# A change to a kernel

A Trainium2 kernel in Tile. Each change is traced through the code before it is run; then its result is given, and at the end why.

## The inputs

From the reference program:

~~~python
D_MODEL = 1024
BATCH = 1
SEQ = 512
DEPTH = 2
GRID_W = 64
CTX_LEN = 256
MIX_WIDTH = D_MODEL
RET_WIDTH = MIX_WIDTH // 2
POOL_WIDTH = MIX_WIDTH - RET_WIDTH
RET_HEADS = 4
RET_HEAD_DIM = RET_WIDTH // RET_HEADS
RET_CHUNK = 128
POOL_WINDOWS = (2, 4, 8, 16)
POOL_GROUPS = len(POOL_WINDOWS)
POOL_GROUP_DIM = POOL_WIDTH // POOL_GROUPS
IN_PROJ_WIDTH = 4 * RET_WIDTH + POOL_WIDTH
IN_PROJ_SPLITS = (RET_WIDTH, 2 * RET_WIDTH, 3 * RET_WIDTH, 4 * RET_WIDTH)
N_GROUPS = 4
EXPERTS_PER_GROUP = 8
N_EXPERTS = N_GROUPS * EXPERTS_PER_GROUP
TOP_K = 2
EXPERT_FF = D_MODEL // 2
MOE_BLOCK = 128
ROPE_BASE = 10000.0
NORM_EPS = 1e-6
kernel_name = "hybrid_retention_pool_hmoe_dit"
_drawn_inputs = setup_inputs
def setup_inputs(seed: int = 0) -> dict:
    key = jax.random.key(seed)
    ks = jax.random.split(key, 24)
    f32 = jnp.float32
    def nrm(k, shape, scale):
        return jax.random.normal(k, shape, f32) * scale
    gamma0 = 1.0 - 2.0 ** (-5.0 - np.arange(RET_HEADS, dtype=np.float32))
    logit0 = jnp.asarray(np.log(gamma0 / (1.0 - gamma0)), f32)
    return {
        "x": nrm(ks[0], (BATCH, SEQ, D_MODEL), 1.0),
        "c": nrm(ks[1], (BATCH, D_MODEL), 1.0),
        "ctx": nrm(ks[2], (BATCH, CTX_LEN, D_MODEL), 1.0),
        "c_ctx": nrm(ks[3], (D_MODEL,), 1.0),
        "ada_w": nrm(ks[4], (DEPTH, D_MODEL, 6 * D_MODEL), 0.5 * D_MODEL ** -0.5),
        "ada_b": nrm(ks[5], (DEPTH, 6 * D_MODEL), 0.02),
        "norm1_g": 1.0 + nrm(ks[6], (DEPTH, D_MODEL), 0.1),
        "w_in": nrm(ks[7], (DEPTH, D_MODEL, IN_PROJ_WIDTH), D_MODEL ** -0.5),
        "decay_fwd": logit0[None, :] + nrm(ks[8], (DEPTH, RET_HEADS), 0.05),
        "decay_bwd": logit0[None, :] + nrm(ks[9], (DEPTH, RET_HEADS), 0.05),
        "pool_w": nrm(ks[10], (DEPTH, POOL_GROUPS, POOL_GROUP_DIM, POOL_GROUP_DIM), POOL_GROUP_DIM ** -0.5),
        "pool_scale": 1.0 + nrm(ks[11], (DEPTH, POOL_WIDTH), 0.1),
        "w_out": nrm(ks[12], (DEPTH, MIX_WIDTH, D_MODEL), MIX_WIDTH ** -0.5),
        "norm2_g": 1.0 + nrm(ks[13], (DEPTH, D_MODEL), 0.1),
        "router_g_w": nrm(ks[14], (DEPTH, D_MODEL, N_GROUPS), D_MODEL ** -0.5),
        "router_g_b": nrm(ks[15], (DEPTH, N_GROUPS), 0.01),
        "router_e_w": nrm(ks[16], (DEPTH, D_MODEL, N_EXPERTS), D_MODEL ** -0.5),
        "router_e_b": nrm(ks[17], (DEPTH, N_EXPERTS), 0.01),
        "exp_w_gate": nrm(ks[18], (DEPTH, N_EXPERTS, D_MODEL, EXPERT_FF), D_MODEL ** -0.5),
        "exp_w_up": nrm(ks[19], (DEPTH, N_EXPERTS, D_MODEL, EXPERT_FF), D_MODEL ** -0.5),
        "exp_w_down": nrm(ks[20], (DEPTH, N_EXPERTS, EXPERT_FF, D_MODEL), EXPERT_FF ** -0.5),
        "final_norm_g": 1.0 + nrm(ks[21], (D_MODEL,), 0.1),
    }
def setup_inputs(seed=0):
    import zlib
    import numpy as np
    out = dict(_drawn_inputs(seed))
    spreads = {}
    factors = {'router_g_b': 32.017, 'router_e_b': 6.64}
    for name, (base, spread) in spreads.items():
        noise = np.random.default_rng([zlib.crc32(name.encode()), seed]).standard_normal(out[name].shape)
        drawn = base * np.exp(spread * noise) if base else spread * noise
        out[name] = __import__('jax').numpy.asarray(drawn.astype(out[name].dtype))
    for name, factor in factors.items():
        out[name] = (out[name] * factor).astype(out[name].dtype)
    return out
~~~

## The kernel

This version passes the check below. Parts that the changes do not touch are left out, as marked.

~~~python
import math
from contextlib import ExitStack
import concourse.bass as bass
import concourse.tile as tile
from concourse import mybir
from concourse._compat import with_exitstack
F32 = mybir.dt.float32
F16 = mybir.dt.float16
BF16 = mybir.dt.bfloat16
I32 = mybir.dt.int32
U32 = mybir.dt.uint32
AF = mybir.ActivationFunctionType
ALU = mybir.AluOpType
AX = mybir.AxisListType
ET = mybir.EngineType
D = 1024
NLAT = 512
NCTX = 256
DEPTH = 2
H = 4
KC = 8
NE = 32
FF = 512
CAP = 96
WS = 64.0
IWS = 1.0 / WS
VS = 1024.0
EPS = 1e-6
KSC = 128.0 ** -0.5
# ... lines 30 to 36 stand in the diff
@with_exitstack
def kernel_body(ctx: ExitStack, tc: tile.TileContext, a: dict, out: bass.AP):
    nc = tc.nc
    pc = ctx.enter_context(tc.tile_pool(name="const", bufs=1))
    pg = ctx.enter_context(tc.tile_pool(name="g", bufs=NG))
    prw = ctx.enter_context(tc.tile_pool(name="r", bufs=NR))
    pw = ctx.enter_context(tc.tile_pool(name="w", bufs=10))
    ps_ = ctx.enter_context(tc.tile_pool(name="s", bufs=6))
    pp = ctx.enter_context(tc.tile_pool(name="p", bufs=8, space=bass.MemoryType.PSUM))
    pd = ctx.enter_context(tc.tile_pool(name="d", bufs=1, space=bass.MemoryType.DRAM))
    ctx.enter_context(tc.manual_schedule())
    def G(shape, dt, name):
        return pg.tile(shape, dt, name=name, tag="G")
    def R(shape, dt, name):
        return prw.tile(shape, dt, name=name, tag="R")
    def W(shape, dt, name="wt"):
        return pw.tile(shape, dt, name=name, tag="W")
    def S(shape, dt=F32, name="st"):
        return ps_.tile(shape, dt, name=name, tag="S")
    def P(shape, name="pt"):
        return pp.tile(shape, F32, name=name, tag="P")
# ... lines 58 to 63 stand in the diff
            return ("ada", l, s, c), a["ada0"][l, c], [128, 4, 512]
        return ("ada", l, s, c), a["ada_w"][l, :, 2048:4096].rearrange("(p c) f -> p c f", c=KC)[:, c, :], [128, 2048]
    def mod_item(l, sec, q):
        return ("mod", l, sec, q), a["ada_w"][l, :, sec * D:(sec + 1) * D].rearrange(
            "(p c) f -> p c f", c=KC)[:, 2 * q:2 * q + 2, :], [128, 2, D]
    def win_item(l, g, hf):
        return ("win", l, g, hf), a["w_in"][l, g, hf * 512:(hf + 1) * 512, :].rearrange(
            "(c p) f -> p c f", p=128), [128, 4, 512]
    def wout_item(l, n, hf):
        return ("wout", l, n, hf), a["w_out"][l, hf * 512:(hf + 1) * 512, n * 512:(n + 1) * 512].rearrange(
            "(c p) f -> p c f", p=128), [128, 4, 512]
    def exp_item(l, e, m, hf):
        if m < 2:
            src = a[("exp_w_gate", "exp_w_up")[m]][l, e, hf * 512:(hf + 1) * 512, :].rearrange(
                "(p c) f -> p c f", c=4)
            return ("exp", l, e, m, hf), src, [128, 4, 512]
        src = a["exp_w_down"][l, e, hf * 256:(hf + 1) * 256, :].rearrange("(c p) f -> p c f", p=128)
        return ("exp", l, e, m, hf), src, [128, 2, 1024]
# ... lines 82 to 92 left out
    for l in range(DEPTH):
        if l:
            items += [win_item(l, g, hf) for g in (4, 0) for hf in range(2)]
        else:
            for n in (0, 1, "w0", 2, 3, "w1", 4, 5, 6, 7):
                items.append(win_item(0, 4, int(n[1])) if isinstance(n, str) else ada_item(0, 0, n))
        for n in range(20):
            mi, sub = divmod(n, 4)
            if sub < 2 and l <= mi < 4:
                items.append(win_item(l, MATS[mi + 1], sub))
            if mi == 4 and sub >= 2:
# ... lines 104 to 112 stand in the diff
        while st["nl"] < len(items) and st["nl"] - st["ng"] < st["depth"]:
            key, src, shape = items[st["nl"]]
            t = R(shape, F32, "raw")
            nc.sync.dma_start(out=t, in_=src)
            raws[key] = t
            st["nl"] += 1
    def get(*key):
        assert items[st["ng"]][0] == key, (items[st["ng"]][0], key)
        if key not in raws:
            st["depth"] = max(st["depth"], 1)
            pump()
        t = raws.pop(key)
        st["ng"] += 1
        return t
# ... lines 127 to 156 left out
    tokv = cslice(6)
# ... lines 158 to 169 left out
    A.activation(sel[:, :, 0:2], cv, AF.Silu)
    ones_c = pc.tile([128, 1], F32, name="ones_c")
    V.memset(ones_c, 1.0 / 128.0)
    mhalf = pc.tile([128, 8], F32, name="mhalf")
    V.memset(mhalf, -0.5)
    ones32 = pc.tile([128, 32], F32, name="ones32")
    V.memset(ones32, 1.0)
    ones16 = pc.tile([128, 128], F16, name="ones16")
# ... lines 178 to 184 stand in the diff
    lg = pc.tile([128, 16], F32, name="lg")
    nlg = pc.tile([128, 16], F32, name="nlg")
    lg128 = pc.tile([128, 16], F32, name="lg128")
    cdec = pc.tile([128, 16], F32, name="cdec")
    kdec = pc.tile([128, 16], F32, name="kdec")
    def decay_tables():
        lgx = pc.tile([128, 4, 16], F32, name="lgx")
        u, z, z2, acc = (lgx[:, i, :] for i in range(4))
        V.tensor_scalar(u, dec, -1.0, None, op0=ALU.mult)
        V.tensor_tensor(u, u, dec, op=ALU.max)
        A.activation(u, u, AF.Exp, scale=-1.0)
        V.tensor_scalar(z, u, 2.0, None, op0=ALU.add)
        V.reciprocal(z, z)
        V.tensor_tensor(z, z, u, op=ALU.mult)
        V.tensor_tensor(z2, z, z, op=ALU.mult)
# ... lines 200 to 205 left out
        V.tensor_tensor(acc, acc, z, op=ALU.mult)
        V.tensor_scalar(lg, dec, 0.0, None, op0=ALU.min)
        V.scalar_tensor_tensor(lg, acc, -2.0, lg, op0=ALU.mult, op1=ALU.add)
        V.tensor_scalar(nlg, lg, -1.0, None, op0=ALU.mult)
        V.tensor_scalar(lg128, lg, 128.0, None, op0=ALU.mult)
# ... lines 211 to 217 left out
    def ada_chunk(l, s, c):
# ... lines 219 to 221 left out
        pt = adaps[l, s]
        raw = get("ada", l, s, c)
# ... lines 224 to 239 left out
        V.tensor_tensor(bt, pt, bt, op=ALU.add)
# ... lines 241 to 252 left out
    def mod_chunk(l, sec, q):
        nv = 2 if l == 0 or sec < 2 else 1
        raw = get("mod", l, sec, q)
# ... lines 256 to 277 left out
    def mod_sums(keep=0):
        while len(mod_done) > keep:
            l, sec, nv = mod_done.pop(0)
# ... lines 281 to 324 left out
    def mod_rows(l, sec, nv=2, tmp_=True):
        t = (R if tmp_ else G)([128, nv, D], F32, "modrow")
        nc.scalar.dma_start(out=t, in_=modr[l][sec, 0:nv].unsqueeze(0).to_broadcast([128, nv, D]))
        return t
# ... lines 329 to 333 left out
        A.activation(sq, xin, AF.Square, accum_out=ss)
# ... lines 335 to 338 left out
        A.activation(hi, t, AF.Copy, scale=WS)
        V.scalar_tensor_tensor(lo, t, WS, hi, op0=ALU.mult, op1=ALU.subtract)
    convs = {}
    def conv_w(kind, l, g, hf):
        if hf == 0:
            convs[kind, l, g] = (G([128, KC, 512], F16, "whi"), G([128, KC, 512], F16, "wlo"))
        hi, lo = convs[kind, l, g]
        t = get(kind, l, g, hf)
        conv_half(t, hi[:, 4 * hf:4 * hf + 4, :], lo[:, 4 * hf:4 * hf + 4, :])
        pump()
    def mm3(o, lh, ll, rh, rl, first, last):
        T.matmul(o, lhsT=lh, rhs=rh, start=first, stop=False)
        T.matmul(o, lhsT=lh, rhs=rl, start=False, stop=False)
        T.matmul(o, lhsT=ll, rhs=rh, start=False, stop=last)
    def split(hi, lo, src, eng=None):
        A.activation(hi, src, AF.Copy)
        (eng or V).tensor_tensor(lo, src, hi, op=ALU.subtract)
    SEGS = ((0, 0, 4), (1, 4, 2))
    def x_transpose(xtiles, v, chunks, dst):
        nt = SEGS[v][2]
        pts = [P([128, 512], "xT") for _ in chunks]
# ... lines 360 to 363 left out
        for pt, c in zip(pts, chunks):
# ... lines 365 to 368 left out
    def mod_flush(keep=0):
        while len(mod_pend) > keep:
            lo, tmp, hi, eng = mod_pend.pop(0)
            eng.tensor_tensor(lo, tmp, hi, op=ALU.subtract)
    def modulate(l, hT, src, v, c, in_sbuf):
# ... lines 374 to 377 left out
        hi = hTh[:, c, :] if v == 0 else hTc[:, 0, c, :]
        lo = hTl[:, c, :] if v == 0 else hTc[:, 1, c, :]
        if in_sbuf:
            V.tensor_scalar(src, src, sc, sh, op0=ALU.mult, op1=ALU.add)
            A.activation(hi, src, AF.Copy)
            tmp = src
        else:
            tmp = W([128, 512], F32, "hmod")[:, :n]
# ... lines 386 to 389 left out
    def x_transpose_mod(l, xtiles, hT, v, chunks=range(KC)):
        nt = SEGS[v][2]
        gs_ = 4 if v == 0 else 2
        for c0 in chunks[::gs_]:
            pts = [P([128, 512], "xT") for _ in range(gs_)]
# ... lines 395 to 409 left out
        (eng or V).tensor_scalar(late[0], late[0], late[1], None, op0=ALU.mult)
    def proj_T(hT, wt, col, do_ctx=True, do_lat=True):
        hTh, hTl, hTc = hT
        hi, lo = wt
        sl = slice(col * 128, (col + 1) * 128)
# ... lines 415 to 424 left out
    def pool_lat(hT, wt, pls, chunks, groups=range(4)):
        hi, lo = wt
        for c in chunks:
            for g in groups:
                sl = slice(g * 128, (g + 1) * 128)
# ... lines 430 to 432 left out
        hi, lo = wt
        sl = slice(256, 384)
        for t0, nt in ((0, 4), (4, 2)):
# ... lines 436 to 468 left out
        A.activation(qf, iot, AF.Exp, scale=lg[:, kf:kf + 1], bias=lg[:, kf:kf + 1])
        A.activation(qb, iot, AF.Exp, scale=nlg[:, kb:kb + 1], bias=lg128[:, kb:kb + 1])
        V.tensor_tensor(dm, dm, ident, op=ALU.add)
# ... lines 472 to 476 left out
        for t0, nt in ((0, 4), (4, 2)):
# ... lines 478 to 489 left out
        for dst, k_, t in ((pA[:, 0], f, 4), (pA[:, 1], b, 5), (pA[:, 2], f, 5), (pA[:, 3], b, 4),
                           (pB[:, 0], f, 0), (pC[:, 0], b, 3), (pB[:, 1], f, 1), (pC[:, 1], b, 2),
                           (pB[:, 2], f, 2), (pC[:, 2], b, 1)):
            T.matmul(dst, lhsT=k_[:, t, :], rhs=vt[:, t, :], start=True, stop=True)
        V.tensor_copy(sg_[:, 0:2], pA[:, 0:2])
        add = [(pA[:, 2], pA[:, 3])] + [(pB[:, i], pC[:, i]) for i in range(3)]
# ... lines 496 to 500 left out
    def ret_scores(job):
# ... lines 502 to 504 left out
        for t0, nt in job["segs"]:
            pst = P([128, 4, 128], "pS")
            for i in range(nt):
                sl = slice((t0 + i) * 128, (t0 + i + 1) * 128)
# ... lines 509 to 512 left out
        for d, t0, nt in ((0, 0, 4), (1, 0, 4), (0, 5, 1), (1, 4, 1)):
            if t0 >= 4 and len(job["segs"]) < 2:
                continue
            sl = slice(t0 * 128, (t0 + nt) * 128)
            Q.tensor_tensor(r3(rt1[:, d, sl]), r3(qt[:, sl]), dtb[:, 1 + d:2 + d].to_broadcast([128, nt, 128]),
                            op=ALU.mult)
    def ret_o(job):
        vt, gt, rt1, sg_ = job["vt"], job["gt"], job["rt1"], job["st"]
        job["sq"], job["og"] = [], []
        for (t0, nt), sw in zip(job["segs"], job["sw"]):
            po = P([128, 512], "po")
            for i in range(nt):
                t = t0 + i
                sl = slice(t * 128, (t + 1) * 128)
# ... lines 527 to 541 left out
    def ret_mean(job):
        job["rs"] = []
        pm = P([128, 512], "pm")
        for (t0, nt), sq in zip(job["segs"], job["sq"]):
# ... lines 546 to 548 left out
        nt = sum(n for _, n in job["segs"])
        rs = S([128, 6], F32, "rs4")
# ... lines 551 to 553 left out
    def ret_out(job):
        rs = job["rs"]
        for (t0, nt), og in zip(job["segs"], job["og"]):
# ... lines 557 to 563 left out
    def pool_front(l, g, pl, pcx):
        w = WINS[g]
        nt = 808 if pcx is not None else 528
# ... lines 567 to 580 left out
        lo_, hi_ = 1, nt
        k_ = 2
        while k_ < w:
            d = k_ // 2
            lo_, hi_ = lo_ + d, hi_ - d
# ... lines 586 to 597 left out
    def pool_mm(pf, mix, pwt):
        l, g, cur, streams = pf
        for o, n, _, t0 in streams:
            pq = P([128, 512], "pq")
            T.matmul(pq[:, :n], lhsT=pwt[:, g, :], rhs=cur[:, o:o + n], start=True, stop=True)
            tmp = W([128, 512], F32, "pqs")
# ... lines 604 to 682 left out
    def out_and_route(l, mix, job, nt):
        mh, ml, mc = mix
        nv = 2 if nt > 4 else 1
        wts = [convs.pop(("wout", l, 0))]
        rt = Route(l, nt)
        h2 = []
# ... lines 689 to 712 left out
        def resid(i, n, eng):
# ... lines 714 to 716 left out
            tmp = W([128, 512], F32, "ytmp")
            V.tensor_tensor(tmp, pyt, rows[0][:, v, n * 512:(n + 1) * 512], op=ALU.mult)
            eng.tensor_tensor(xx[:, n * 512:(n + 1) * 512], xx[:, n * 512:(n + 1) * 512], tmp, op=ALU.add)
        def norm2(i, last):
# ... lines 721 to 723 left out
            if i % 2 == 0:
                h2.append(G([128, 2, 2, D], F16, f"h2_{i // 2}"))
            ht = h2[i // 2]
            for n in range(2):
                sl = slice(n * 512, (n + 1) * 512)
                hf_ = W([128, 512], F32, "h2f")
                xs_ = xx[:, sl].rearrange("q (p c) -> q c p", c=4)
# ... lines 731 to 737 stand in the diff
                    V.scalar_tensor_tensor(hv, xs_, ss, rows[1 + v][:, 1, sl].rearrange("q (c p) -> q c p", c=4),
                                           op0=ALU.mult, op1=ALU.mult)
                    (V if last else Q).tensor_tensor(hf_, hf_, rows[1 + v][:, 0, sl], op=ALU.add)
                hi, lo = ht[:, 0, i % 2, sl], ht[:, 1, i % 2, sl]
                A.activation(hi, hf_, AF.Copy)
# ... lines 743 to 748 stand in the diff
            nc.scalar.dma_start(out=xs[l][i * 128:(i + 1) * 128, :], in_=xx)
        def rt_tr(i, qs):
            for q in qs:
                pt = P([128, 4, 128], "h2p")
                for m in range(4):
                    c = 4 * q + m
                    T.transpose(pt[:, m, :], XS[i // 2][:, i % 2, c * 128:(c + 1) * 128], ident)
                hb = W([128, 512], F32, "h2T")
                A.copy(hb, pt.rearrange("p m n -> p (m n)"))
# ... lines 758 to 772 left out
        lows = []
# ... lines 774 to 825 left out
        for i in range(nt):
# ... lines 827 to 847 left out
            elif i:
                rt_mm(i - 1, lastt)
                if not lastt:
                    rt.choose(i - 1)
            if lastt:
                y_mm(i, 1, (4, 5), False)
                rt_tr(i, (0,))
                y_mm(i, 1, (6, 7), True)
            else:
                y_mm(i, 1, parts[1][1], True)
# ... lines 858 to 863 stand in the diff
                rt_logits(i - 1)
                rt.choose(i - 1)
                break
            square(i)
            if i == 0:
                conv_e(l, 0, 0, 1)
            if i >= nt - 3:
                conv_e(l, 0, 1, i - (nt - 3))
            if i % 2 == 0 and i and nt > i + 2:
                load_x(i // 2 + 1)
        st["depth"] = NR
# ... lines 875 to 880 stand in the diff
        pe = W([128, nt, CAP], F16, "pe")
        rt.choose(i, [lambda j=j: make_sel(pe, rt.posm[:, :, 0:1], (j,), V) for j in range(i)])
        g0 = gather_first(h2, pe, nt, range(2))
        low = norm2(i, True)
# ... lines 885 to 890 stand in the diff
    class Route:
        def __init__(self, l, nt):
            self.nt = nt
            self.tmp = G([128, nt, 232], F32, "rtmp")
            self.L = self.tmp[:, :, 0:40]
            V.memset(self.L[:, :, 36:40], -1e30)
            self.ix = W([128, nt, 16], U32, "rix")
            self.oh = W([128, nt, 32], F16, "roh")
# ... lines 899 to 904 stand in the diff
            g8, e8, em, pen, o1 = t[:, 40:48], t[:, 48:56], t[:, 56:88], t[:, 88:120], t[:, 120:152]
            gf, ef = t[:, 216:217], t[:, 217:219]
            between = list(between)
            def gap():
                if between:
                    between.pop(0)()
# ... lines 911 to 924 left out
            V.tensor_scalar(o1, iot32, ef[:, 0:1], None, op0=ALU.is_equal)
            V.scalar_tensor_tensor(self.oh[:, i], iot32, ef[:, 1:2], o1, op0=ALU.is_equal, op1=ALU.add)
        def positions(self, i0, i1):
            nt, oh = i1 - i0, self.oh
            pos = P([128, 512], "pos")[:, 0:nt * 32].rearrange("p (t e) -> p t e", e=32)
            for i in range(i0, i1):
                for j in range(i + 1):
# ... lines 932 to 937 stand in the diff
            gs, w1, w2, ex = (tmp[:, :, 220 + i] for i in range(4))
            def bc(x, n=32):
                return x.unsqueeze(2).to_broadcast([128, nt, n])
            V.tensor_tensor(g0, self.L[:, :, 32:36], bc(tmp[:, :, 40], 4), op=ALU.subtract)
# ... lines 942 to 948 stand in the diff
            V.reciprocal(gs, gs)
# ... lines 950 to 963 stand in the diff
            for j in range(nt):
                T.matmul(cnt, lhsT=ones16, rhs=self.oh[:, j, :], start=(j == 0), stop=(j == nt - 1))
            ov = self.ov
            nb, cu, cv_ = ov[:, 0], ov[:, 1], ov[:, 2]
            V.tensor_copy(cv_, cnt)
            V.tensor_scalar(nb, cv_, float(CAP), None, op0=ALU.is_gt)
            m = 2
            while m * CAP < nt * 128:
                V.scalar_tensor_tensor(nb, cv_, float(m * CAP), nb, op0=ALU.is_gt, op1=ALU.add)
                m += 1
            src, dst = nb, cu
            for k_ in (1, 2, 4, 8, 16):
                V.tensor_copy(dst[:, 0:k_], src[:, 0:k_])
                V.tensor_tensor(dst[:, k_:], src[:, k_:], src[:, 0:32 - k_], op=ALU.add)
                src, dst = dst, (cv_ if dst is cu else cu)
            self.nb, self.cum = nb, src
            V.tensor_copy(self.novi, src[0:1, 31:32])
    def make_sel(dst, posb, tiles, eng=None):
        for i in tiles:
            (eng or Q).tensor_scalar(dst[:, i, :], iot1, posb[:, i, :], None, op0=ALU.is_equal)
    def gather_mm(h2, pe, nt, tiles, pts):
        for k, pt in pts:
            q, r = divmod(k, 2)
            for m in range(4):
                c = 4 * q + m
                for i in tiles:
                    T.matmul(pt[:, m, :], lhsT=h2[i // 2][:, r, i % 2, c * 128:(c + 1) * 128],
                             rhs=pe[:, i, :], start=False, stop=(i == nt - 1 and m == 3))
# ... lines 992 to 999 stand in the diff
        gather_mm(h2, pe, nt, (nt - 1,), pts)
        xh = W([128, KC, CAP], F16, "xh")
        xl = W([128, KC, CAP], F16, "xl")
# ... lines 1003 to 1023 stand in the diff
        for i in range(nt):
            T.matmul(pv[0:CAP, 0:4], lhsT=pe[:, i, :], rhs=v4e(i), start=(i == 0), stop=(i == nt - 1))
        sv = S([128, 8], F32, "sv")
        si = S([128, 1], I32, "si")
        V.tensor_copy(sv[0:CAP, 0:1], pv[0:CAP, 0:1])
        V.tensor_reduce(sv[0:CAP, 1:2], pv[0:CAP, 1:4], axis=AX.X, op=ALU.add)
# ... lines 1030 to 1038 stand in the diff
        xh, xl = xe
        for f in range(4):
            sl = slice(f * 128, (f + 1) * 128)
            for c in range(KC):
                mm3(out_ps[:, f, :], hi[:, c, sl], lo[:, c, sl], xh[:, c, :], xl[:, c, :], c == 0, c == KC - 1)
    def act_gate(pg_):
# ... lines 1045 to 1077 stand in the diff
            yn = yt[0:CAP, n * 512:(n + 1) * 512]
            eng.tensor_tensor(yn, yn, gs[n], op=ALU.mult)
# ... lines 1080 to 1091 stand in the diff
        hi, lo = convs[l, e, m]
        t = get("exp", l, e, m, hf)
        k_ = 4 if m < 2 else 2
        conv_half(t, hi[:, k_ * hf:k_ * hf + k_, :], lo[:, k_ * hf:k_ * hf + k_, :])
        pump()
    def conv_hi(l, e, m, hf):
        k_ = 4 if m < 2 else 2
        sl = slice(k_ * hf, k_ * hf + k_)
        hi, lo = convs[l, e, m]
        t = get("exp", l, e, m, hf)
        A.activation(hi[:, sl, :], t, AF.Copy, scale=WS)
        return lo[:, sl, :], t, hi[:, sl, :]
    def conv_lo(low):
        lo, t, hi = low
        V.scalar_tensor_tensor(lo, t, WS, hi, op0=ALU.mult, op1=ALU.subtract)
        pump()
# ... lines 1108 to 1123 stand in the diff
            nov = vals[0]
            bc = pc.tile([128, 6], F32, name=f"bc{l}")
            eix = pc.tile([1, 1], I32, name=f"eix{l}")
            V.memset(bc[:, 0:1], -1.0)
            with tc.If(nov > 0):
                with tc.For_i(0, nov) as _i:
                    V.tensor_scalar(bc[:, 0:1], bc[:, 0:1], 1.0, None, op0=ALU.add)
                    cmp, eq = rt.ov[:, 3], rt.ov[:, 4]
                    V.tensor_scalar(cmp, rt.cum, bc[:, 0:1], None, op0=ALU.is_le)
# ... lines 1133 to 1145 left out
                    pb, vf = wt[:, 256:256 + nt].unsqueeze(2), wt[:, 264:264 + nt]
                    V.tensor_tensor(pm, posm, eqb, op=ALU.mult)
                    V.tensor_reduce(pb[:, :, 0], pm, axis=AX.X, op=ALU.add)
                    V.tensor_scalar(pb[:, :, 0], pb[:, :, 0], bc[:, 3:4], None, op0=ALU.subtract)
                    vb = W([128, nt, 4], F16, "vb2")
                    for q in range(4):
                        V.tensor_tensor(pm, v4[:, :, :, q], eqb, op=ALU.mult)
                        V.tensor_reduce(vf, pm, axis=AX.X, op=ALU.add)
# ... lines 1154 to 1161 stand in the diff
                        hi, lo = (w.rearrange("p (c n) -> p c n", c=KC if m < 2 else 4) for w in wb)
                        nm = ("exp_w_gate", "exp_w_up", "exp_w_down")[m]
                        rr, k_ = (512, 4) if m < 2 else (256, 2)
                        for hf in range(2):
                            raw = rawb.rearrange("p (c n) -> p c n", c=k_)
                            nc.sync.dma_start(out=raw, in_=a[nm][l, bass.ds(ev, 1), hf * rr:(hf + 1) * rr, :].rearrange(
                                "a (p c) f -> p (a c) f" if m < 2 else "a (c p) f -> p (a c) f", p=128))
                            conv_half(raw, hi[:, k_ * hf:k_ * hf + k_, :], lo[:, k_ * hf:k_ * hf + k_, :])
                        return hi, lo
                    pgt = P([128, 4, CAP], "pgate")
                    gate_up(weights(0), xe, pgt)
# ... lines 1173 to 1184 stand in the diff
            for i in range(4):
                eng.dma_start(out=xl[i // 2][:, i % 2, :], in_=xs[l][i * 128:(i + 1) * 128, :])
        def sel_transposed(pe):
            pt = P([128, 512], "pst")
            for i in range(4):
                T.matmul(pt[0:CAP, i * 128:(i + 1) * 128], lhsT=pe[:, i, :], rhs=ident16, start=True, stop=True)
# ... lines 1191 to 1206 stand in the diff
        def add_last(selT, yh):
            for i in range(4):
                for n in range(2):
                    sl = slice(n * 512, (n + 1) * 512)
                    pt = P([128, 512], "pcm")
                    for r in range(2):
                        T.matmul(pt, lhsT=selT[0:CAP, i * 128:(i + 1) * 128], rhs=yh[0:CAP, r, sl],
                                 start=(r == 0), stop=(r == 1))
# ... lines 1215 to 1279 stand in the diff
    pump()
    dtabs = decay_tables()
    next(dtabs)
    norm_in_place(xt)
    V.tensor_scalar(iot1, iot[:, 0:CAP], 1.0, None, op0=ALU.add)
    V.tensor_scalar(tri16, dtab, 0.0, None, op0=ALU.is_gt)
    V.tensor_copy(ident16, ident)
    V.tensor_scalar(dpos, dtab, 0.0, None, op0=ALU.max)
# ... lines 1288 to 1301 left out
    raw = get("win", 0, 4, 0)
# ... lines 1303 to 1343 left out
    h2, rt, pe0 = out_and_route(0, mix, job, 6)
# ... lines 1345 to 1352 left out
    for hf in range(2):
# ... lines 1354 to 1360 left out
    h2, rt, pe0 = out_and_route(1, mix, job, 4)
# ... lines 1362 to 1365 left out
    xl = moe(1, h2, rt, pe0, 4, load_fg)
# ... lines 1367 to 1375 left out
def _constants(np):
# ... lines 1377 to 1398 left out
    tokv = (np.arange(6)[None, :] * 128 + p[:, None] + 1).astype(f)
# ... lines 1400 to 1406 left out
def _arrays(inputs):
# ... lines 1408 to 1413 left out
    gn = g["norm1_g"].reshape(DEPTH, 1, KC, 128)
# ... lines 1415 to 1452 left out
~~~

## The check

Each version is built for the chip and then run in the instruction-level simulator with its race detector on. The run must end, and the outputs must be finite and agree with the reference within bounds. A version can fail by a data race, a semaphore race, a deadlock, NaN or inf, wrong values, a read of memory that it has not written, or a refusal by the build. The simulator fills memory that was never written with NaN and refuses most reads of bytes that still belong to an earlier tile. Tile gives a tile its slot at its first write; tiles of one tag take their slots in the order in which the code first writes them, while other ready work may be reordered; a deadlock over slots is found when the kernel is built.

## Change 1, to the kernel above

~~~diff
--- before.py
+++ after.py
@@ -30,7 +30,6 @@
 WINS = (2, 4, 8, 16)
 NG = 14
 NR = 7
-EARLY_UP = 28
 CF0 = 522
 ADA_PE = [0, 1, 2, 3, 4, 4, 6, 6, 8, 8, 10, 12, 12, 14, 16, 18]
 ADA_DVE = [5, 7, 9, 11, 13, 15, 17, 18]
@@ -58,6 +57,7 @@
     V, A, Q, T = nc.vector, nc.scalar, nc.gpsimd, nc.tensor
     modr = [pd.tile([6, 2, D], F32, name=f"modr{l}") for l in range(DEPTH)]
     xs = [pd.tile([6 * 128, D], F32, name=f"xs{l}") for l in range(DEPTH)]
+    hs = [pd.tile([6 * 128, 2 * D], F16, name=f"hs{l}") for l in range(DEPTH)]
     items = []
     def ada_item(l, s, c):
         if s == 0:
@@ -104,9 +104,10 @@
                 items.append(wout_item(l, 0, sub - 2))
             items += ada_plan[l][n]
         items += [wout_item(l, 1, 0), wout_item(l, 1, 1)]
-        ex = [exp_item(l, e, m, hf) for e in range(NE) for m in range(3) for hf in range(2)]
-        items += ex[:2]
-        items += ex[2:]
+        order = [(0, 0), (0, 1), (0, 2), (1, 0), (1, 1)]
+        for e in range(1, NE):
+            order += [(e + 1, 0), (e, 2), (e + 1, 1)] if e + 1 < NE else [(e, 2)]
+        items += [exp_item(l, e, m, hf) for e, m in order for hf in range(2)]
     st = {"nl": 0, "ng": 0, "depth": 4}
     raws = {}
     def pump():
@@ -178,7 +179,7 @@
     V.memset(ones16, 1.0)
     tri16 = pc.tile([128, 128], F16, name="tri16")
     ident16 = pc.tile([128, 128], F16, name="ident16")
-    zero16 = pc.tile([1, 4 * CAP], F16, name="zero16")
+    zero16 = pc.tile([1, 128], F16, name="zero16")
     V.memset(zero16, 0.0)
     dpos = pc.tile([128, 128], F32, name="dpos")
     dneg = pc.tile([128, 128], F32, name="dneg")
@@ -731,7 +732,9 @@
                 hv = hf_.rearrange("q (c p) -> q c p", c=4)
                 if last and n == 0:
                     A.activation(hv, xs_, AF.Copy, scale=ss)
-                    lows.append(conv_hi(l, 0, 2, 1))
+                    natives[l, 0] = get("exp", l, 0, 2, 1)
+                    new_conv(l, 1, 0)
+                    lows.append(conv_hi(l, 1, 0, 0))
                     Q.tensor_tensor(hf_, hf_, rows[1 + v][:, 1, sl], op=ALU.mult)
                     Q.tensor_tensor(hf_, hf_, rows[1 + v][:, 0, sl], op=ALU.add)
                 else:
@@ -743,6 +746,9 @@
                 if last and n:
                     return lambda: V.tensor_tensor(lo, hf_, hi, op=ALU.subtract)
                 Q.tensor_tensor(lo, hf_, hi, op=ALU.subtract)
+        def store_rows(i):
+            nc.sync.dma_start(out=hs[l][i * 128:(i + 1) * 128, :].rearrange("p (r d) -> p r d", r=2),
+                              in_=h2[i // 2][:, :, i % 2, :])
         def square(i):
             xx = XS[i // 2][:, i % 2, :]
             ssx[i] = rms(xx)
@@ -858,6 +864,8 @@
             if i == 1:
                 rt_mm(0)
                 rt.choose(0)
+            if i > 1:
+                store_rows(i - 2)
             resid(i, 1, V)
             if lastt:
                 rt_tr(i, (1,))
@@ -875,6 +883,7 @@
         pump()
         i = nt - 1
         square(i)
+        store_rows(i - 1)
         rt_mm(i, True)
         rt.positions(0, i)
         rt_logits(i)
@@ -885,6 +894,7 @@
         rt.positions(i, nt)
         make_sel(pe, rt.posm[:, :, 0:1], (i,), V)
         low()
+        store_rows(i)
         g0 += gather_first(h2, pe, nt, range(2, 4))
         conv_lo(lows.pop())
         return h2, rt, (pe, g0)
@@ -899,6 +909,8 @@
             self.v4 = pc.tile([128, nt, 32, 4], F16, name=f"rv{l}", tag="rv")
             self.posm = pc.tile([128, nt, 32], F32, name=f"rp{l}", tag="rp")
             self.ov = pc.tile([128, 6, 32], F32, name=f"ov{l}", tag="ov")
+            self.si = pc.tile([128, 32], I32, name=f"si{l}", tag="si")
+            self.sv = pc.tile([128, 2, 32], F32, name=f"sv{l}", tag="sv")
             self.novi = pc.tile([1, 1], I32, name=f"nov{l}")
         def choose(self, i, between=()):
             t, L, ix = self.tmp[:, i], self.L[:, i], self.ix[:, i]
@@ -932,6 +944,37 @@
                     T.matmul(pos[:, i - i0, :], lhsT=(tri16 if j == i else ones16), rhs=oh[:, j, :],
                              start=(j == 0), stop=(j == i))
             V.scalar_tensor_tensor(self.posm[:, i0:i1], pos, 1.0, oh[:, i0:i1], op0=ALU.add, op1=ALU.mult)
+        def slots(self):
+            nt, tmp, oh = self.nt, self.tmp, self.oh
+            o1, o2, t1 = tmp[:, :, 120:152], tmp[:, :, 152:184], tmp[:, :, 184:216]
+            ps = tmp[:, :, 224:226]
+            tv = tokv[:, 0:nt].unsqueeze(2).to_broadcast([128, nt, 32])
+            rs = W([128, 2, nt, 32], F16, "rtok")
+            V.tensor_tensor(o2, oh, o1, op=ALU.subtract)
+            self.ph = []
+            for k, o in enumerate((o1, o2)):
+                V.tensor_tensor(t1, self.posm, o, op=ALU.mult)
+                V.tensor_reduce(ps[:, :, k], t1, axis=AX.X, op=ALU.add)
+                V.tensor_tensor(rs[:, k], o, tv, op=ALU.mult)
+                ph = W([128, nt, CAP], F16, "ph")
+                make_sel(ph, ps[:, :, k:k + 1], range(nt), V)
+                self.ph.append(ph)
+            pt = self.table([rs[:, k] for k in range(2)], 32)
+            t = W([128, 32], F32, "tok")[0:CAP]
+            V.tensor_copy(t, pt)
+            dead = W([128, 32], F32, "dead")[0:CAP]
+            V.tensor_scalar(dead, t, 0.5, 8192.0, op0=ALU.is_lt, op1=ALU.mult)
+            V.scalar_tensor_tensor(self.si[0:CAP], t, -1.0, dead, op0=ALU.add, op1=ALU.add)
+            if nt > 4:
+                V.tensor_scalar(self.sv[0:CAP, 1], t, NLAT + 0.5, None, op0=ALU.is_gt)
+        def table(self, rs, n):
+            nt = self.nt
+            pt = P([128, 512], "ptab")[0:CAP, 0:n]
+            for k in range(2):
+                for i in range(nt):
+                    T.matmul(pt, lhsT=self.ph[k][:, i, :], rhs=rs[k][:, i],
+                             start=(k == i == 0), stop=(k == 1 and i == nt - 1))
+            return pt
         def values(self):
             nt, tmp, oh, v4 = self.nt, self.tmp, self.oh, self.v4
             g0, o1, o2, tv = tmp[:, :, 56:60], tmp[:, :, 120:152], tmp[:, :, 152:184], tmp[:, :, 184:216]
@@ -942,7 +985,6 @@
             V.tensor_tensor(ex, tmp[:, :, 49], tmp[:, :, 48], op=ALU.subtract)
             A.activation(g0, g0, AF.Exp)
             A.activation(ex, ex, AF.Exp)
-            V.tensor_tensor(o2, oh, o1, op=ALU.subtract)
             V.tensor_tensor(v4[:, :, :, 0], oh, bc(tokv[:, 0:nt]), op=ALU.mult)
             V.tensor_reduce(gs, g0, axis=AX.X, op=ALU.add)
             V.tensor_scalar(w1, ex, 1.0, None, op0=ALU.add)
@@ -950,14 +992,22 @@
             V.reciprocal(w1, w1)
             V.tensor_tensor(w1, w1, gs, op=ALU.mult)
             V.tensor_tensor(w2, w1, ex, op=ALU.mult)
-            V.tensor_tensor(o1, o1, bc(w1), op=ALU.mult)
-            V.tensor_tensor(o2, o2, bc(w2), op=ALU.mult)
-            V.tensor_tensor(tv, o1, o2, op=ALU.add)
-            V.tensor_scalar(tv, tv, VS, None, op0=ALU.mult)
-            for q in range(1, 4):
-                V.tensor_copy(v4[:, :, :, q], tv)
-                if q < 3:
-                    V.tensor_tensor(tv, tv, v4[:, :, :, q], op=ALU.subtract)
+            rs = []
+            for k, (o, w) in enumerate(((o1, w1), (o2, w2))):
+                V.scalar_tensor_tensor(tv, o, VS, bc(w), op0=ALU.mult, op1=ALU.mult)
+                rs.append(W([128, nt, 3, 32], F16, "rwt"))
+                for q in range(3):
+                    V.tensor_copy(rs[k][:, :, q], tv)
+                    if q < 2:
+                        V.tensor_tensor(tv, tv, rs[k][:, :, q], op=ALU.subtract)
+            for q in range(3):
+                V.tensor_tensor(v4[:, :, :, q + 1], rs[0][:, :, q], rs[1][:, :, q], op=ALU.add)
+            pt = self.table(rs, 96)
+            t = W([128, 96], F32, "tw")[0:CAP]
+            V.tensor_copy(t, pt)
+            V.tensor_tensor(t[:, 0:32], t[:, 0:32], t[:, 32:64], op=ALU.add)
+            V.tensor_tensor(t[:, 0:32], t[:, 0:32], t[:, 64:96], op=ALU.add)
+            V.tensor_scalar(self.sv[0:CAP, 0], t[:, 0:32], IWS / VS, None, op0=ALU.mult)
         def overflow(self):
             nt = self.nt
             cnt = P([128, 512], "cnt")[:, 0:32]
@@ -992,8 +1042,8 @@
     def gather_first(h2, pe, nt, ks):
         pts = [(k, P([128, 4, CAP], "pgx")) for k in ks]
         for _, pt in pts:
-            T.matmul(pt.rearrange("p m n -> p (m n)"), lhsT=zero16[0:1, 0:128], rhs=zero16[0:1, 0:4 * CAP],
-                     start=True, stop=False)
+            T.matmul(pt.rearrange("p m n -> p (m n)"), lhsT=zero16,
+                     rhs=ident16[0:1].unsqueeze(1).to_broadcast([1, 3, 128]), start=True, stop=False)
         gather_mm(h2, pe, nt, range(nt - 1), pts)
         return pts
     def gather_last(h2, pe, nt, pts):
@@ -1003,21 +1053,24 @@
         for k, pt in pts:
             A.copy((xl if k % 2 else xh)[:, 4 * (k // 2):4 * (k // 2) + 4, :], pt)
         return xh, xl
-    def gather(h2, pe, nt):
+    def fetch(l, xg, si):
+        Q.indirect_dma_start(
+            out=xg[0:CAP], out_offset=None, in_=hs[l],
+            in_offset=bass.IndirectOffsetOnAxis(ap=si, axis=0), bounds_check=6 * 128 - 1, oob_is_err=False)
+    def turn(xg):
+        out = []
+        for r in range(2):
+            pt = pp.tile([128, KC, CAP], F16, name="pgx", tag="P")
+            for c in range(KC):
+                o = r * D + c * 128
+                T.transpose(pt[:, c, :], xg[0:CAP, o:o + 128], ident16[0:CAP, 0:CAP])
+            out.append(pt)
+        return out
+    def turned(pts):
         xh = W([128, KC, CAP], F16, "xh")
         xl = W([128, KC, CAP], F16, "xl")
-        for q in range(2):
-            for r, dst in ((0, xh), (1, xl)):
-                pt = P([128, 4, CAP], "pgx")
-                for m in range(4):
-                    c = 4 * q + m
-                    for i in range(nt):
-                        T.matmul(pt[:, m, :], lhsT=h2[i // 2][:, r, i % 2, c * 128:(c + 1) * 128],
-                                 rhs=pe[:, i, :], start=(i == 0), stop=(i == nt - 1))
-                if r == 0:
-                    A.copy(dst[:, 4 * q:4 * q + 4, :], pt)
-                else:
-                    V.tensor_copy(dst[:, 4 * q:4 * q + 4, :], pt)
+        V.tensor_copy(xh, pts[0])
+        A.copy(xl, pts[1])
         return xh, xl
     def slot_vals(pe, v4e, nt):
         pv = P([128, 512], "psv")
@@ -1030,9 +1083,7 @@
         V.tensor_scalar(sv[0:CAP, 1:2], sv[0:CAP, 1:2], IWS / VS, None, op0=ALU.mult)
         V.tensor_scalar(sv[0:CAP, 2:3], sv[0:CAP, 0:1], 0.5, 8192.0, op0=ALU.is_lt, op1=ALU.mult)
         V.scalar_tensor_tensor(si[0:CAP], sv[0:CAP, 0:1], -1.0, sv[0:CAP, 2:3], op0=ALU.add, op1=ALU.add)
-        if nt > 4:
-            V.tensor_scalar(sv[0:CAP, 4:5], sv[0:CAP, 0:1], NLAT + 0.5, None, op0=ALU.is_lt)
-            V.tensor_scalar(sv[0:CAP, 5:6], sv[0:CAP, 0:1], NLAT + 0.5, None, op0=ALU.is_gt)
+        V.tensor_scalar(sv[0:CAP, 3:4], sv[0:CAP, 0:1], NLAT + 0.5, None, op0=ALU.is_gt)
         return sv, si
     def gate_up(w, xe, out_ps):
         hi, lo = w
@@ -1045,33 +1096,32 @@
         sg = W([128, 4, CAP], F32, "sg")
         A.activation(sg, pg_, AF.Silu, scale=IWS)
         return sg
-    def act_up(pu, sg):
-        V.scalar_tensor_tensor(sg, pu, IWS, sg, op0=ALU.mult, op1=ALU.mult)
-        at = W([128, 2, 4, CAP], F16, "at")
-        A.copy(at[:, 0], sg)
-        V.tensor_tensor(at[:, 1], sg, at[:, 0], op=ALU.subtract)
+    def act_mult(pu, sg):
+        V.scalar_tensor_tensor(sg[:, 0:2], pu[:, 0:2], IWS, sg[:, 0:2], op0=ALU.mult, op1=ALU.mult)
+        V.tensor_tensor(sg[:, 2:4], pu[:, 2:4], sg[:, 2:4], op=ALU.mult)
+    def act_split(sg):
+        at = W([128, 2, 2, CAP], F16, "at")
+        A.copy(at[:, 0], sg[:, 0:2])
+        V.tensor_tensor(at[:, 1], sg[:, 0:2], at[:, 0], op=ALU.subtract)
         return at
-    def down(w, at, sv, yt):
+    def down_mm(w, raw, at, sg, n):
         hi, lo = w
-        for n in range(2):
-            pt = P([128, 512], "pdn")
-            for f in range(4):
-                mm3(pt[0:CAP, :], at[:, 0, f, :], at[:, 1, f, :], hi[:, f, n * 512:(n + 1) * 512],
-                    lo[:, f, n * 512:(n + 1) * 512], f == 0, f == 3)
-            A.activation(yt[0:CAP, n * 512:(n + 1) * 512], pt[0:CAP, :], AF.Copy, scale=sv[0:CAP, 1:2])
-    def gate_rows(yg, sv, g2r, nv):
+        sl = slice(n * 512, (n + 1) * 512)
+        pt = P([128, 512], "pdn")
+        for f in range(2):
+            mm3(pt[0:CAP, :], at[:, 0, f, :], at[:, 1, f, :], hi[:, f, sl], lo[:, f, sl], f == 0, False)
+        for f in range(2, 4):
+            T.matmul(pt[0:CAP, :], lhsT=sg[:, f, :], rhs=raw[:, f - 2, sl], start=False, stop=(f == 3))
+        return pt
+    def down_out(pt, wcol, yt, n):
+        A.activation(yt[0:CAP, n * 512:(n + 1) * 512], pt[0:CAP, :], AF.Copy, scale=wcol)
+    def gate_rows(yg, ctx, g2r, nv):
         if nv == 1:
             return [g2r[0:CAP, 0, n * 512:(n + 1) * 512] for n in range(2)]
-        gs = []
-        gc = W([128, 512], F32, "gc")[0:CAP, :]
-        for n in range(2):
-            sl = slice(n * 512, (n + 1) * 512)
-            gn = yg[0:CAP, 1, sl]
-            Q.tensor_tensor(gn, g2r[0:CAP, 0, sl], sv[0:CAP, 4:5].to_broadcast([CAP, 512]), op=ALU.mult)
-            Q.tensor_tensor(gc, g2r[0:CAP, 1, sl], sv[0:CAP, 5:6].to_broadcast([CAP, 512]), op=ALU.mult)
-            Q.tensor_tensor(gn, gn, gc, op=ALU.add)
-            gs.append(gn)
-        return gs
+        gn = yg[0:CAP, 1, :]
+        Q.tensor_scalar(gn, g2r[0:CAP, 1, :], ctx, None, op0=ALU.mult)
+        Q.tensor_tensor(gn, gn, g2r[0:CAP, 0, :], op=ALU.add)
+        return [gn[:, n * 512:(n + 1) * 512] for n in range(2)]
     def scatter(l, yg, si, gs, eng):
         yt = yg[:, 0, :]
         for n in range(2):
@@ -1080,12 +1130,16 @@
         scatter_rows(l, yg, si)
     def scatter_rows(l, yg, si):
         Q.indirect_dma_start(
-            out=xs[l], out_offset=bass.IndirectOffsetOnAxis(ap=si[0:CAP, :1], axis=0),
+            out=xs[l], out_offset=bass.IndirectOffsetOnAxis(ap=si, axis=0),
             in_=yg[0:CAP, 0, :], in_offset=None, bounds_check=6 * 128 - 1, oob_is_err=False,
             compute_op=ALU.add)
+    natives = {}
     def new_conv(l, e, m):
-        shp = [128, KC, 512] if m < 2 else [128, 4, 1024]
-        convs[l, e, m] = (G(shp, F16, "whi"), G(shp, F16, "wlo"))
+        if m == 2:
+            t = G([128, 2, 2, 1024], F16, "wd")
+            convs[l, e, m] = (t[:, 0], t[:, 1])
+            return
+        convs[l, e, m] = (G([128, KC, 512], F16, "whi"), G([128, KC, 512], F16, "wlo"))
     def conv_e(l, e, m, hf):
         if hf == 0:
             new_conv(l, e, m)
@@ -1108,16 +1162,6 @@
     def moe(l, h2, rt, pe0, nt, post_load=None):
         nv = 2 if nt > 4 else 1
         posm, v4 = rt.posm, rt.v4
-        pes = {}
-        def prep(e):
-            pe = W([128, nt, CAP], F16, "pe")
-            make_sel(pe, posm[:, :, e:e + 1], range(nt))
-            pes[e] = pe
-        def front_x(e):
-            return gather(h2, pes[e], nt)
-        def front_v(e):
-            pe = pes.pop(e)
-            return slot_vals(pe, lambda i: v4[:, i, e, :], nt)
         def overflow_blocks():
             _, vals = nc.values_load_multi_w_load_instructions(
                 rt.novi[0:1, 0:1], engines=mybir.ALL_ENGINES, min_val=0, max_val=16)
@@ -1154,8 +1198,9 @@
                         V.tensor_copy(vb[:, :, q], vf)
                     pe = W([128, nt, CAP], F16, "pe")
                     make_sel(pe, pb, range(nt))
-                    xe = gather(h2, pe, nt)
                     sv, si = slot_vals(pe, lambda i: vb[:, i, :], nt)
+                    fetch(l, xg[:, 0], si[0:CAP, :1])
+                    xe = turned(turn(xg[:, 0]))
                     rawb = R([128, 2048], F32, "raw")
                     wb = [G([128, 4096], F16, n) for n in ("whi", "wlo")]
                     def weights(m):
@@ -1173,12 +1218,20 @@
                     sg = act_gate(pgt)
                     put = P([128, 4, CAP], "pup")
                     gate_up(weights(1), xe, put)
-                    at = act_up(put, sg)
-                    wd = weights(2)
+                    act_mult(put, sg)
+                    V.tensor_scalar(sg[:, 2:4], sg[:, 2:4], IWS, None, op0=ALU.mult)
+                    at = W([128, 2, 4, CAP], F16, "atf")
+                    split(at[:, 0], at[:, 1], sg)
+                    hi, lo = weights(2)
                     yg = G([128, 2, D], F32, "ye")
-                    gs = gate_rows(yg, sv, g2r, nv)
-                    down(wd, at, sv, yg[:, 0, :])
-                    scatter(l, yg, si, gs, V)
+                    gs = gate_rows(yg, sv[0:CAP, 3:4], g2r, nv)
+                    for n in range(2):
+                        pt = P([128, 512], "pdn")
+                        sl = slice(n * 512, (n + 1) * 512)
+                        for f in range(4):
+                            mm3(pt[0:CAP, :], at[:, 0, f, :], at[:, 1, f, :], hi[:, f, sl], lo[:, f, sl], f == 0, f == 3)
+                        down_out(pt, sv[0:CAP, 1:2], yg[:, 0, :], n)
+                    scatter(l, yg, si[0:CAP, :1], gs, V)
                 load_latent(nc.gpsimd)
         xl = []
         def load_latent(eng=nc.sync):
@@ -1191,16 +1244,13 @@
             t = W([128, 512], F16, "selT")
             A.copy(t[0:CAP], pt[0:CAP])
             return t
-        def last_down(w, at):
-            hi, lo = w
+        def last_down(w, raw, at, sg, yg, e, gs):
             yh = G([128, 2, D], F16, "yh")
             for n in range(2):
-                pt = P([128, 512], "pdn")
                 sl = slice(n * 512, (n + 1) * 512)
-                for f in range(4):
-                    mm3(pt[0:CAP, :], at[:, 0, f, :], at[:, 1, f, :], hi[:, f, sl], lo[:, f, sl], f == 0, f == 3)
+                pt = down_mm(w, raw, at, sg, n)
                 yn = yg[0:CAP, 0, sl]
-                V.scalar_tensor_tensor(yn, pt[0:CAP, :], sv[0:CAP, 1:2], gs[n], op0=ALU.mult, op1=ALU.mult)
+                V.scalar_tensor_tensor(yn, pt[0:CAP, :], rt.sv[0:CAP, 0, e:e + 1], gs[n], op0=ALU.mult, op1=ALU.mult)
                 A.activation(yh[0:CAP, 0, sl], yn, AF.Copy)
                 (V if n else Q).tensor_tensor(yh[0:CAP, 1, sl], yn, yh[0:CAP, 0, sl], op=ALU.subtract)
             return yh
@@ -1215,65 +1265,134 @@
                     xx = xl[i // 2][:, i % 2, sl]
                     V.tensor_tensor(xx, pt, xx, op=ALU.add)
         st["depth"] = NR
-        pes[0], g0 = pe0
-        xe = gather_last(h2, pes[0], nt, g0)
+        lows = []
+        def hi_(e, m, hf):
+            if hf == 0:
+                new_conv(l, e, m)
+            lows.append(conv_hi(l, e, m, hf))
+        def lo_():
+            conv_lo(lows.pop(0))
+        def native(e):
+            natives[l, e] = get("exp", l, e, 2, 1)
+        def weight(e):
+            return rt.sv[0:CAP, 0, e:e + 1]
+        def slot(e):
+            return rt.si[0:CAP, e:e + 1]
+        def rows_of(e):
+            yg = G([128, 2, D], F32, "ye")
+            return yg, gate_rows(yg, rt.sv[0:CAP, 1, e:e + 1], g2r, nv)
+        xg = G([128, 2, 2 * D], F16, "xg")
+        Q.memset(xg[0:CAP].bitcast(F32), 0.0)
+        pe, g0 = pe0
+        xe = gather_last(h2, pe, nt, g0)
+        pgt = P([128, 4, CAP], "pgate")
+        gate_up(convs.pop((l, 0, 0)), xe, pgt)
+        rt.slots()
+        for e in (1, 2):
+            fetch(l, xg[:, e % 2], slot(e))
+        hi_(1, 0, 1)
+        sg = act_gate(pgt)
+        g2r = mod_rows(l, 3, nv, False)
+        if nv == 2:
+            Q.tensor_tensor(g2r[:, 1, :], g2r[:, 1, :], g2r[:, 0, :], op=ALU.subtract)
+        put = P([128, 4, CAP], "pup")
+        gate_up(convs.pop((l, 0, 1)), xe, put)
+        lo_()
+        hi_(1, 1, 0)
+        act_mult(put, sg)
+        at = act_split(sg)
+        lo_()
         rt.values()
-        g2r = mod_rows(l, 3, nv, False)
-        sv = None
-        for e in range(NE):
-            nx = e + 1 < NE
-            early = e >= EARLY_UP
-            if e == NE - 2:
+        hi_(1, 1, 1)
+        yg, gs = rows_of(0)
+        w, raw = convs.pop((l, 0, 2)), natives.pop((l, 0))
+        xt_ = turn(xg[:, 1])
+        for n in range(2):
+            pt = down_mm(w, raw, at, sg, n)
+            if n == 0:
+                xe = turned(xt_)
+            down_out(pt, weight(0), yg[:, 0, :], n)
+        lo_()
+        scatter(l, yg, slot(0), gs, Q)
+        pgt = P([128, 4, CAP], "pgate")
+        gate_up(convs.pop((l, 1, 0)), xe, pgt)
+        hi_(2, 0, 0)
+        sg = act_gate(pgt)
+        lo_()
+        hi_(2, 0, 1)
+        xt_ = turn(xg[:, 0])
+        xn = turned(xt_)
+        lo_()
+        hi_(1, 2, 0)
+        native(1)
+        lo_()
+        put = P([128, 4, CAP], "pup")
+        gate_up(convs.pop((l, 1, 1)), xe, put)
+        hi_(2, 1, 0)
+        lo_()
+        hi_(2, 1, 1)
+        for e in (3, 4):
+            fetch(l, xg[:, e % 2], slot(e))
+        xe = xn
+        pes = None
+        for e in range(1, NE):
+            nx, nx2 = e + 1 < NE, e + 2 < NE
+            act_mult(put, sg)
+            at = act_split(sg)
+            if lows:
+                lo_()
+            sgd = sg
+            w, raw = convs.pop((l, e, 2)), natives.pop((l, e))
+            yg, gs = rows_of(e)
+            if e == NE - 4:
+                pes = W([128, nt, CAP], F16, "pe")
+                make_sel(pes, posm[:, :, NE - 1:NE], range(4))
+            if not nx:
+                break
+            pgt = P([128, 4, CAP], "pgate")
+            gate_up(convs.pop((l, e + 1, 0)), xe, pgt)
+            if nx2:
+                for hf in range(2):
+                    hi_(e + 2, 0, hf)
+                    lo_()
+            sg = act_gate(pgt)
+            hi_(e + 1, 2, 0)
+            native(e + 1)
+            lo_()
+            pt = down_mm(w, raw, at, sgd, 0)
+            down_out(pt, weight(e), yg[:, 0, :], 0)
+            if nx2:
+                hi_(e + 2, 1, 0)
+            pt = down_mm(w, raw, at, sgd, 1)
+            down_out(pt, weight(e), yg[:, 0, :], 1)
+            scatter(l, yg, slot(e), gs, Q)
+            if nx2:
+                xn = turned(turn(xg[:, e % 2]))
+                lo_()
+                hi_(e + 2, 1, 1)
+                if e + 4 < NE:
+                    fetch(l, xg[:, e % 2], slot(e + 4))
+            else:
                 st["depth"] = NR - 1
-            if nx:
-                prep(e + 1)
-            yg = G([128, 2, D], F32, "ye")
-            if sv is not None:
-                gs = gate_rows(yg, sv, g2r, nv)
-            pgt = P([128, 4, CAP], "pgate")
-            gate_up(convs.pop((l, e, 0)), xe, pgt)
-            sg = act_gate(pgt)
-            if nx:
-                conv_e(l, e + 1, 0, 0)
-                if not early:
-                    conv_e(l, e + 1, 0, 1)
-            put = P([128, 4, CAP], "pup")
-            gate_up(convs.pop((l, e, 1)), xe, put)
-            at = act_up(put, sg)
-            if sv is None:
-                sv, si = front_v(e)
-                gs = gate_rows(yg, sv, g2r, nv)
-            if nx:
-                conv_e(l, e + 1, *((0, 1) if early else (1, 0)))
-                xe = front_x(e + 1)
-                if early:
-                    conv_e(l, e + 1, 1, 0)
-                conv_e(l, e + 1, 1, 1)
-            else:
-                overflow_blocks()
-                if l == 0:
-                    st["depth"] = 4
-                    conv_w("win", 1, 4, 0)
-                    conv_w("win", 1, 4, 1)
-                yh = last_down(convs.pop((l, e, 2)), at)
-                if l == 0:
-                    scatter_rows(l, yg, si)
-                add_last(selT, yh)
-                break
-            down(convs.pop((l, e, 2)), at, sv, yg[:, 0, :])
-            scatter(l, yg, si, gs, Q)
-            if e == NE - 2:
                 xl += [G([128, 2, D], F32, "xl") for _ in range(2)]
                 load_latent()
-                selT = sel_transposed(pes[e + 1])
+                selT = sel_transposed(pes)
                 if post_load:
                     post_load()
-            if nx:
-                sv, si = front_v(e + 1)
-                conv_e(l, e + 1, 2, 0)
-                conv_e(l, e + 1, 2, 1)
+            put = P([128, 4, CAP], "pup")
+            gate_up(convs.pop((l, e + 1, 1)), xe, put)
+            xe = xn
             if e == 8:
                 rt.overflow()
+        overflow_blocks()
+        if l == 0:
+            st["depth"] = 4
+            conv_w("win", 1, 4, 0)
+            conv_w("win", 1, 4, 1)
+        yh = last_down(w, raw, at, sgd, yg, NE - 1, gs)
+        if l == 0:
+            scatter_rows(l, yg, slot(NE - 1))
+        add_last(selT, yh)
         return xl
     iot1 = pc.tile([128, CAP], F16, name="iot1")
     st["depth"] = NR
~~~

### Trace

1. Hunks in order.
 - `EARLY_UP` goes. `hs[l]`, a DRAM tensor [768, 2048] F16, is added.
 - The expert items are reordered: (0,0),(0,1),(0,2),(1,0),(1,1), then (e+1,0),(e,2),(e+1,1).
 - `zero16` shrinks to [1,128]; the zeroing matmul takes `ident16[0:1]` broadcast as moving operand.
 - `norm2` keeps raw (0,2,1) in `natives` and starts converting (1,0,0). `store_rows` copies h2 to `hs`.
 - `Route` gains `si`, `sv`, `slots`, `table`; `values` is rewritten.
 - `gather` becomes `fetch` (indirect DMA), `turn` (F16 transposes in tag P) and `turned`.
 - `down_mm` uses two converted chunks and two raw F32 chunks, read straight from an R tile.
 - `new_conv` packs down weights into one G tile. Overflow blocks use `xg[:, 0]`.
 - The expert loop is pipelined; `st["depth"] = NR - 1` moves to the end of trip e = 30.

2. Zeroing matmul. The output is 4*96 = 384 columns and the moving operand 3*128 = 384. The stationary operand is zero and the identity row is finite, written by `V.tensor_copy(ident16, ident)`. The product is 0 and the bits are set over all columns, so later `start=False` matmuls add. Closed.

3. `hs` rows. In the loop `store_rows(i - 2)` covers 0..nt-3; after the break come `store_rows(i - 1)` for nt-2 and `store_rows(i)` for nt-1 after `low()`. All 6 (or 4) tiles are stored before the first `fetch`. The row layout is hi in 0..1023, lo in 1024..2047, and `turn` reads `r * D + c * 128`, the same chunk order as `gather_mm`. The loop's calls to `norm2` are left out, but none for nt-2 follows the break, so it was already written.

4. Dead slots. t = 0 gives dead = 8192 and si = 8191, above `bounds_check` 767, so the row is skipped both ways. Does the skipped row hold NaN? `Q.memset(xg[0:CAP].bitcast(F32), 0.0)` fills both halves first; later it holds an older expert's finite row, and the scatter drops it. Closed.

5. `turn` in PSUM: 8*96*2 = 1536 bytes, one bank; each run is 96 elements, starts at a multiple of 192 bytes, and is even and aligned. The Trainium skill's PSUM page says such 2-byte transposes put each element at its own address. The output is evacuated by V and A. Legal.

6. Scratch columns: `ps` is tmp[224:226] of 232; `gs, w1, w2, ex` end at 223. `o2` is written in `slots` and reused by `values`, which no longer computes it but is called later. Closed.

7. Order of `get`. Route end: (0,2,1), (1,0,0). Prologue: (1,0,1),(1,1,0),(1,1,1),(2,0,0),(2,0,1),(1,2,0),(1,2,1),(2,1,0),(2,1,1). Trip e = 1: (3,0,*),(2,2,0),(2,2,1),(3,1,*). Trip e = 30: (31,2,0),(31,2,1). This matches the list, so the assertion holds.

8. Scale of the mixed accumulation. Converted chunks carry WS, with `sg[:, 0:2]` multiplied by IWS*pu. Raw chunks carry 1, with `sg[:, 2:4]` multiplied by pu, which has WS. Both sums carry WS, and `sv` has IWS/VS. Consistent.

9. R slots in steady state. R has NR = 7. `get` increments `ng`, but a native raw stays live until `down_mm`. Can `pump` then ask for more than 7? With depth 7 it emits seven loads beyond `ng`, plus the native, so a load on the sync queue waits for the native's release. In trip e, release of native(e) needs (e+2,1,0) at the latest, seven items after native(e). Before it, items +1 to +5 are converted and freed, leaving native(e), native(e+1) and that item live. Loads precede in order, so it resolves within the trip.

10. Last trips, l = 0. At e = 30 depth is still NR = 7: the lowering line now stands after the scatter, in the `else`. Earlier in the same trip `hi_(e + 1, 2, 0)`, `native(e + 1)`, `lo_()` run; `conv_lo` ends in `pump()`. At that point `ng` has passed every layer-0 expert item, and layer 1 supplies more: `win_item(1, 4, *)`, `win_item(1, 0, *)`, then further wins, mod items and wouts. So `pump` brings `nl - ng` to 7: seven layer-1 raws. With native(31) that is eight live R tiles against seven slots. Setting depth to 6 afterwards does not withdraw a load already emitted.

11. Who frees one before `overflow_blocks()`? native(30) is freed by the two `down_mm` of trip 30; (31,2,0) by its own `conv_lo`. The layer-1 raws must be taken in order, the first by `conv_w("win", 1, 4, 0)`, printed after `overflow_blocks()`; an earlier `get` of it, even in an unseen `post_load`, would break that call's assertion. native(31) is read as `raw` in `last_down`, also after. So at the block six layer-1 raws plus native(31) fill all seven slots, and the seventh raw is still waiting.

12. Inside the block stands `rawb = R([128, 2048], F32, "raw")`, written by `nc.sync.dma_start(out=raw, ...)`. It is a ninth R tile. Its slot can come only from readers behind the `If`, which is scheduled as a unit that later instructions cannot enter. The seventh layer-1 load, before the block, has the same problem: its slot too comes from behind the block. Does any earlier line cure this? The old loop set `NR - 1` at the top of trip 30 and held no native raw, so six raws left one slot for `rawb`. Here neither holds; even depth 6 in time would fill seven slots with the native.

13. Is it dependent on routing? The block is built whatever `nov` is, so the slot request exists at build time. In layer 1 no further items follow, and slots would be free; layer 0 comes first.

14. Remaining places: G tiles `xg`, `wd`, `ye` are 8 KiB each, as `whi`. `Q` operands in `gate_rows` are SBUF. `xg` reuse between `turn` and `fetch` is a tracked dependency.

15. Weighing: operands, scales and unwritten bytes close. The R slots at the layer-0 overflow block do not: seven held tiles are released only behind the block that needs another. This is met on every schedule, when the slots are assigned at build. The forecast is a slot deadlock.

Verdict before the run: it deadlocks (chance of passing: 6 in 100).

### Result

The version deadlocked.

~~~text
DeadlockException: Deadlock detected!
Tile raw_12552 (needed by I-12553, InstDMACopy from kernel.py::117) is waiting for a slot of tag 'R' of pool 'r' (bufs=7); all of that tag's slots are held by raw_12271, raw_12275, raw_12282, raw_12284, raw_12337, raw_12443, raw_12550.
If the tiles on a line above must be live at the same time, raise bufs= for their tag or give some of them another tag.
  line 1568, in kernel: with tile.TileContext(nc) as tc:
~~~

## Trying a fix

Steps 10 to 12 found this. raw_12552 is the seventh layer-1 load of the `pump` at kernel.py::117. By the order of the pumps, raw_12271 is native(31), and raw_12275, raw_12282, raw_12284, raw_12337, raw_12443 and raw_12550 are the six before it.

~~~diff
--- before.py
+++ after.py
@@ -1356,4 +1356,6 @@
                     hi_(e + 2, 0, hf)
                     lo_()
+            else:
+                st["depth"] = NR - 2
             sg = act_gate(pgt)
             hi_(e + 1, 2, 0)
@@ -1374,5 +1376,4 @@
                     fetch(l, xg[:, e % 2], slot(e + 4))
             else:
-                st["depth"] = NR - 1
                 xl += [G([128, 2, D], F32, "xl") for _ in range(2)]
                 load_latent()
~~~

Trip 30's first `pump` leaves two expert raws and five layer-1 raws ahead. The two `get` calls then leave five, so at depth 5 the last `lo_()` loads nothing. Five raws, native(31) and `rawb` make seven. Fewer loads ahead add no new slot demand. A second fault may lie behind the deadlock: slots of tags W or G in the block, or a refusal or race in the new indirect fetch, which the trace could not run. Chance of passing: 68 in 100.

The patched version passed the check.

The run confirms that five raws ahead let the block get its slot, and that no second fault showed in the check, though it was not run on a chip. The patch cures the fault. At the block five layer-1 raws are loaded ahead, against six in the kernel before the change. In layer 1 no item is left, so the lower depth changes nothing there.

## Why change 1 failed

`st["nl"] - st["ng"]` counts loads not yet taken; a raw taken by `native` still holds its slot until `down_mm` has read it, and for native(31) that is in `last_down`, behind the block. So the loads ahead plus that native plus `rawb` must fit the seven slots of tag R, and first writes of one tag keep the order of the code, as the check says. Before the change, `NR - 1` was set at the top of that trip and no native was held, which left `rawb` a slot.

On a chip. The build stops while the instructions are being ordered, so no program exists and nothing reaches a chip.

The trace in hindsight. The real cause was reached. Steps 10 to 12 decided it, and their counts hold on recount.

The result settles which request waits first: the pump's load, as step 11 has it, and not `rawb`, which would come next. The patched version sets depth 5, in line with step 12, which found depth 6 too large; its pass also bears out step 13, that layer 1 has slots free. Step 3's `norm2` order rested on left-out lines.

To carry over. When a change keeps a prefetched tile live after the prefetch counter has counted it as taken, recount the held slots at each place that takes a slot of the same tag before that tile's last read, and count the loads already emitted, which a lower depth set later does not withdraw.
